# A change to a kernel

A Trainium2 kernel in raw Bass. Each change is traced through the code before it is run; then its result is given, and at the end why.

## The inputs

From the reference program:

~~~python
D_MODEL = 1024
BATCH = 1
SEQ = 512
DEPTH = 2
CHUNK = 64
HGRN_BLOCK = 16
SB_BLOCK = 128
N_EVEN = (DEPTH + 1) // 2
N_ODD = DEPTH // 2
A_HEADS = 4
A_DK = 128
A_DV = 128
A_QK = A_HEADS * A_DK
A_V = A_HEADS * A_DV
B_HEADS = 4
B_HD = 128
B_WIDTH = B_HEADS * B_HD
P_EVEN = 2 * A_QK + 2 * A_V + 3 * B_WIDTH
MIX_EVEN = A_V + B_WIDTH
C_HEADS = 8
C_DQK = 64
C_DV = 128
C_QK = C_HEADS * C_DQK
C_V = C_HEADS * C_DV
C_CONV = 4
P_ODD = 2 * C_QK + 2 * C_V + 2 * C_HEADS
FFN_DIM = 2816
FFN_CONV = 3
EPS = 1e-6
DEPTH_2 = 1
HEAD_DIM = 64
N_HEADS = D_MODEL // HEAD_DIM
N_HEADS_A = N_HEADS // 2
N_HEADS_B = N_HEADS - N_HEADS_A
DILATED_CONFIGS = ((128, 1), (512, 4), (2048, 16))
BLOCK = 128
KV_RANK = D_MODEL // 8
IDX_HEADS = 8
IDX_DIM = 64
IDX_SCALE = (IDX_HEADS * IDX_DIM) ** -0.5
TOPK_MAX = 256
D_FF = -(-8 * D_MODEL // (3 * 256)) * 256
D_IN = sum(SPLITS)
_drawn_inputs = setup_inputs
def setup_inputs(seed=0):
    out = dict(first_inputs(seed))
    for name, value in second_inputs(seed + 1).items():
        if name != "x":
            out[name + "_2"] = value
    return out
def setup_inputs(seed=0):
    import zlib
    import numpy as np
    out = dict(_drawn_inputs(seed))
    spreads = {}
    factors = {'norm_mix_g': 4.187,
     'norm_ffn_g': 4.337,
     'hgrn_norm_g': 7.382,
     'odd_conv_b': 7.48,
     'odd_norm_g': 8.0,
     'ffn_conv_b': 5.152,
     'b_ada_2': 3.361,
     'g_attn_2': 3.771,
     'kv_norm_g_2': 8.0,
     'g_ffn_2': 8.0,
     'g_final_2': 2.791}
    for name, (base, spread) in spreads.items():
        noise = np.random.default_rng([zlib.crc32(name.encode()), seed]).standard_normal(out[name].shape)
        drawn = base * np.exp(spread * noise) if base else spread * noise
        out[name] = jnp.asarray(drawn.astype(out[name].dtype))
    for name, factor in factors.items():
        out[name] = (out[name] * factor).astype(out[name].dtype)
    return out
~~~

## The kernel

This version passes the check below. Parts that the changes do not touch are left out, as marked.

~~~python
from contextlib import ExitStack
import numpy as np
import concourse.bass as bass
from concourse import mybir
F32 = mybir.dt.float32
F32R = mybir.dt.float32r
U8 = mybir.dt.uint8
ALU = mybir.AluOpType
ACT = mybir.ActivationFunctionType
ds = bass.ds
P = 128
D = 1024
T = 512
KT = D // P
# ... lines 15 to 18 left out
CHUNK = 1024
RAW = 2
SPL = 4
TRI = sum(T - P * i for i in range(NTB))
NEG = -1e30
TAKEN = -3e38
TOPK = min(256, T // 4)
# ... lines 26 to 32 stand in the diff
    COL[_name] = NCOL
    NCOL += _n
PHASES = [("even_in", 28, (9, 9, 5, 5)), ("even_out", 8, (2, 2, 2, 2)), ("ffn0", 44, (11, 11, 11, 11)),
          ("down0", 24, (2, 2, 2, 2)), ("odd_in", 24, (4, 4, 4, 4)), ("odd_out", 8, (2, 2, 2, 2)),
          ("ffn1", 44, (11, 11, 11, 11)), ("down1", 24, (2, 2, 2, 2)), ("idx_in", 6, (2, 2, 1, 1)),
          ("attn_in", 16, (5, 5, 3, 3)), ("attn_out", 8, (2, 2, 2, 2)), ("ffn2", 44, (11, 11, 11, 11)),
          ("down2", 24, (2, 2, 2, 2))]
N0, G0 = {}, {}
NCHUNK = 0
_g = (1, 1, 1, 1)
for _name, _n, _u in PHASES:
    N0[_name], G0[_name] = NCHUNK, _g
    NCHUNK += _n
    _g = tuple(a + b for a, b in zip(_g, _u))
ADA_EARLY = 16
# ... lines 48 to 90 left out
    mult = (dist >= 0) * ((dist <= 128).astype(int) + (dist % 4 == 0) + (dist % 16 == 0))
# ... lines 92 to 117 left out
def build(nc, x_in, wstream, adastream, c_in, cols_in, const_in, mask_in, gatew_in, wuk_in, wuv_in, out):
    with ExitStack() as ctx:
# ... lines 120 to 125 left out
        whi = [sb(f"w_hi{s}", [P, CHUNK], F32R) for s in range(SPL)]
        wlo = [sb(f"w_lo{s}", [P, CHUNK], F32R) for s in range(SPL)]
# ... lines 128 to 130 left out
        modv = sb("modv", [P, 144])
        modsum = sb("mod_sums", [P, 4])
        acol = sb("acol", [P, 64 + KT])
# ... lines 134 to 138 left out
        rms = sb("rms", [P, 32])
        rst = sb("rstd", [P, 32])
        work = sb("work", [P, 4, T])
        G = [ctx.enter_context(nc.psum_tensor(f"gemm{i}", [P, T], F32)) for i in range(4)]
        M = [ctx.enter_context(nc.psum_tensor(f"mix{i}", [P, T], F32)) for i in range(4)]
# ... lines 144 to 147 left out
        def col(name, i=0, n=1):
            return cols[:, ds(COL[name] + i, n)]
        with ExitStack() as r:
            Hhi = sb("h_hi", [P, KT, T], F32R, r)
            Hlo = sb("h_lo", [P, KT, T], F32R, r)
            Phi = sb("p_hi", [P, FT, T], F32R, r)
            Plo = sb("p_lo", [P, FT, T], F32R, r)
        with ExitStack() as r:
            sb("a_over_h", [P, 2 * KT * T], F32, r)
            ada_early = sb("a_early", [P, ADA_EARLY, CHUNK], F32, r)
# ... lines 158 to 230 left out
        cols_loaded = sem("cols_loaded")
# ... lines 232 to 235 left out
        ada_first = [sem(f"ada_first{i}") for i in range(KT)]
        ada_loaded = [sem(f"ada_loaded{i}") for i in range(ADA_SLOTS)]
        ada_used = sem("ada_used")
# ... lines 239 to 241 left out
        w_split = sem("w_split")
        pe_done = sem("pe_done")
        gfree = [sem(f"gemm_free{i}") for i in range(4)]
# ... lines 245 to 254 left out
        h_ready = sem("h_tiles")
# ... lines 256 to 263 left out
        def sig(name):
            if name not in S:
                S[name] = sem(name)
            return S[name]
# ... lines 268 to 270 left out
        def early(queue, k):
            queue.dma_start(ada_early[:, 2 * k:2 * k + 2, :], adastream[2 * k:2 * k + 2].rearrange("a p n -> p a n")).then_inc(ada_first[k], 16)
        @block.sync
        def _(sp):
            for m in range(2):
                sp.dma_start(X[:, 2 * m:2 * m + 2, :], x_in[:, 2 * m:2 * m + 2, :]).then_inc(x_loaded[m], 16)
            def ada(a, slot):
                sp.wait_ge(ada_used, a - ADA_SLOTS + 1)
                sp.dma_start(ada_raw[:, slot, :], adastream[ds(a, 1)].rearrange("a p n -> p (a n)")).then_inc(ada_loaded[slot], 16)
            def weights(n, slot, wait):
                if wait:
                    sp.wait_ge(w_split, n - RAW + 1)
# ... lines 283 to 312 left out
            sp.wait_ge(h_ready, KT * 5)
# ... lines 314 to 325 left out
        def _(pool):
            def split_at(n, it, u, wait):
                s = u % SPL
                pool.wait_ge(raw_loaded[u % RAW], 16 * (4 // RAW) * it + 16 * (u // RAW) + 16)
                if wait:
                    pool.wait_ge(pe_done, n - SPL + 1)
                    pool.tensor_tensor(pgate[:], pgate[:], pgate[:], ALU.mult)
                pool.tensor_scalar(whi[s][:], raw[:, u % RAW, :], 1.0, 0.0, ALU.mult, ALU.add).then_inc(w_hi_done, 1)
                pool.wait_ge(w_hi_done, n + 1)
                pool.tensor_tensor(wlo[s][:], raw[:, u % RAW, :], whi[s][:].bitcast(F32), ALU.subtract).then_inc(w_split, 1)
# ... lines 336 to 345 left out
        def _(pe):
            def three(out_ap, w_h, w_l, r_h, r_l, first, last):
                pe.matmul(out_ap, w_h, r_h, start=first, stop=False)
                pe.matmul(out_ap, w_h, r_l, start=False, stop=False)
                return pe.matmul(out_ap, w_l, r_h, start=False, stop=last)
            def tile_chunk(n, s, bank, uses):
                pe.wait_ge(w_split, n + 1)
                pe.wait_ge(gfree[bank], uses)
                for k in range(KT):
                    mm = three(G[bank][:], whi[s][:, k * P:(k + 1) * P], wlo[s][:, k * P:(k + 1) * P],
                               Hhi[:, k, :], Hlo[:, k, :], k == 0, k == KT - 1)
                mm.then_inc(pe_done, 1)
            def token_body(n, s0, uses, between=None):
                for u in range(4):
# ... lines 360 to 362 left out
                    pe.wait_ge(w_split, n + u + 1)
                    for j in range(NTB):
                        if u == 0:
                            pe.wait_ge(gfree[j], uses[j])
# ... lines 367 to 373 left out
                    mm.then_inc(pe_done, 1)
            def first_tiles(phase, fill, count=2, before={}):
                for u in range(count):
                    pe.wait_ge(gfree[u], G0[phase][u])
                for k in range(KT):
                    if k in before:
                        before[k]()
                    pe.wait_ge(h_ready, KT * fill + k + 1)
                    for u in range(count):
                        if k == 0 and u % 2 == 0:
                            pe.wait_ge(w_split, N0[phase] + u + 2)
# ... lines 385 to 387 left out
                        if k == KT - 1:
                            mm.then_inc(pe_done, 1)
            def tiles(phase, bodies, done=0, wide=2):
                if done == 0 and phase in FILL:
                    first_tiles(phase, FILL[phase], wide)
                    for u in range(wide, 4):
                        tile_chunk(N0[phase] + u, (N0[phase] + u) % SPL, u, G0[phase][u])
                    first = 1
                else:
                    first = 0
                if bodies > first:
                    with pe.Fori(first, bodies) as i:
                        for u in range(4):
                            tile_chunk(4 * i + N0[phase] + 4 * done + u, (N0[phase] + u) % SPL, u, i + G0[phase][u] + done)
            def down(phase, p_fill):
                with pe.Fori(0, 2) as i:
                    c = 0
                    for m in range(4):
                        k = 0
                        pe.wait_ge(gfree[m], i + G0[phase][m])
                        for nk in DOWN:
                            pe.wait_ge(w_split, 12 * i + N0[phase] + c + 1)
                            for kk in range(nk):
                                if m == 0:
                                    pe.wait_ge(p_ready, FT * p_fill + k + 1)
                                s = (N0[phase] + c) % SPL
                                mm = three(G[m][:], whi[s][:, kk * P:(kk + 1) * P], wlo[s][:, kk * P:(kk + 1) * P],
                                           Phi[:, k, :], Plo[:, k, :], k == 0, k == FT - 1)
                                k += 1
                            mm.then_inc(pe_done, 1)
# ... lines 418 to 421 left out
            def partial_sums(c0, tile, first, last):
                for j in range(NTB):
                    mm = pe.matmul(normps[:, c0 + j:c0 + j + 1], tile[:, j * P:(j + 1) * P], const("ones")[:, 0:1],
                                   start=first and j == 0, stop=last, skip_group_check=True)
# ... lines 426 to 452 left out
                if r not in (0, 6):
                    keep_warm(WARM[2])
            pe.wait_ge(sig("ones_set"), 1)
            for _ in range(WARM[3]):
                pe.matmul(M[0][:, 0:256], sqacc[:, 0:P], sqacc[:, 0:256], start=True, stop=True)
            pe.wait_ge(sq_added, KT - 1)
# ... lines 459 to 468 stand in the diff
                        pe.wait_ge(gfree[u], G0["even_out"][u])
                    pe.wait_ge(sig("lvl_copied"), 26)
                if h == 1:
                    pe.wait_ge(sig("hgrn_y"), 4)
                if h == 3:
                    pe.wait_ge(sig("stick_evict"), 1)
                for u in range(2):
                    pe.wait_ge(gfree[u], G0["even_in"][u] + (6 + h if h < 2 else 9))
                def product(f, i):
                    return pe.matmul(stick_bank(f, i), PT[:, 4 + f, i * P:(i + 1) * P], PT[:, f, i * P:T],
                                     start=not (i == 3 or (f == 2 and i == 2)), stop=True, skip_group_check=True)
                for i in (0, 1, 3, 2) if h < 2 else (0, 1, 3):
                    mm = product(h, i)
                if h == 2:
                    pe.wait_ge(sig("stick_evict"), 1)
                    pe.wait_ge(gfree[1], G0["even_in"][1] + 9)
# ... lines 485 to 487 left out
            def stick_r(h, tiles_, done):
                pe.wait_ge(sig("stick_p"), h + 1)
                for i in tiles_:
                    w = T - P * i
                    bk = stick_bank(h, i)
                    mm = pe.matmul(bk, const("neg_incl"), PP[h % 2][:, OFF_I[i]:OFF_I[i] + w],
                                   start=False, stop=True, skip_group_check=True)
                    for j in range(i + 1, NTB):
                        wj = T - P * j
                        mm = pe.matmul(bk[:, w - wj:w], const("neg_ones"), PP[h % 2][:, OFF_I[j]:OFF_I[j] + wj],
                                       start=False, stop=True, skip_group_check=True)
# ... lines 499 to 539 left out
            def scan_out(h):
# ... lines 541 to 547 left out
                pe.matmul(o[:, 128:256], v[0], AO8[:, h, 0:128], start=False, stop=False, skip_group_check=True)
                pe.matmul(o[:, 384:512], v[2], AO8[:, h, 128:256], start=False, stop=False, skip_group_check=True)
                for i in range(NTB):
                    mm = pe.matmul(o[:, i * P:(i + 1) * P], v[i], AD[:, h, i * P:(i + 1) * P], start=False, stop=(i == 3), skip_group_check=(i < 3))
# ... lines 552 to 560 left out
                pe.wait_ge(sig("hgrn_inverse"), 1)
                if h == 0:
                    pe.wait_ge(sig("hgrn_copied"), 4)
                if h == 3:
                    pe.wait_ge(sig("hgrn_y"), 1)
                token_rows(M[h % 3], 4 * h).then_inc(sig("hgrn_bc"), 1)
# ... lines 567 to 573 stand in the diff
                tile_chunk(N0["even_in"] + c, c % SPL, c % 4, G0["even_in"][c % 4] + 3)
                level(c - 10)
            token_body(N0["even_in"] + 16, N0["even_in"] + 16, [g + 4 for g in G0["even_in"]],
                       between=lambda u: level(5 + u))
            level(9)
            head_chunk(0)
# ... lines 580 to 611 left out
            pe.wait_ge(h_ready, KT * FILL["even_out"] + 7)
            tiles("even_out", 2)
            norm(1)
            tiles("ffn0", 11)
            down("down0", 0)
            norm(2)
            tiles("odd_in", 2)
            pe.wait_ge(sig("gw_split"), 1)
            for k in range(KT):
                w = slice(GW * k, GW * k + GW)
                mm = three(M[2][0:GW, :], gw_hi[:, w], gw_lo[:, w], Hhi[:, k, :], Hlo[:, k, :], k == 0, k == KT - 1)
            mm.then_inc(sig("gate_mm"), 1)
            with pe.Fori(0, 2) as i:
                token_body(4 * i + N0["odd_in"] + 8, N0["odd_in"] + 8, [i + g + 2 for g in G0["odd_in"]])
# ... lines 626 to 629 left out
            def output_gate(c):
                n = N0["odd_in"] + 16 + c
                pe.wait_ge(w_split, n + 1)
                if c:
                    pe.wait_ge(sig("og_out"), c)
                for k in range(KT):
                    mm = three(M[3][:], whi[n % SPL][:, k * P:(k + 1) * P], wlo[n % SPL][:, k * P:(k + 1) * P],
                               Hhi[:, k, :], Hlo[:, k, :], k == 0, k == KT - 1)
                mm.then_inc(pe_done, 1)
# ... lines 639 to 642 left out
            def mscores(h):
                rows = slice(64 * (h % 2), 64 * (h % 2) + 64)
                if h == 0:
                    for u in range(4):
                        pe.wait_ge(gfree[u], G0["odd_out"][u])
# ... lines 648 to 666 left out
            def mdenominator(h):
                pe.matmul(M[0][32:40, :], head_row(h), work[:, 2 + h % 2, :], start=False, stop=True, tile_position=(0, 32),
                          skip_group_check=True).then_inc(sig("mden"), 1)
            def msquares(h):
                pe.matmul(M[0][0:8, :], head_row(h), sqt[:, h % 2, :], start=False, stop=True, tile_position=(0, 0),
                          skip_group_check=True).then_inc(sig("mss"), 1)
# ... lines 673 to 752 left out
            def index_logits(h):
                rows = slice(64 * (h % 2), 64 * (h % 2) + 64)
                bk = M if h % 2 else G
                if h == 0:
                    for u in range(4):
                        pe.wait_ge(gfree[u], G0["attn_in"][u])
# ... lines 759 to 793 left out
            def scores(p):
                if p == 0:
                    pe.wait_ge(sig("vb_copied"), 4)
                    pe.wait_ge(gfree[3], G0["attn_out"][3])
                else:
                    if p == 4:
                        pe.wait_ge(gfree[1], G0["attn_out"][1])
# ... lines 801 to 813 left out
            def turn(p, pieces):
                for c in pieces:
                    n = 5 * p + c
                    pe.wait_ge(sig("att_p"), 2 * p + (1 if c < 2 else 2))
                    if n < 2:
                        pe.wait_ge(gfree[n], G0["attn_out"][n])
# ... lines 820 to 827 left out
            def values(p):
                if p == 0:
                    pe.wait_ge(gfree[2], G0["attn_out"][2])
                else:
                    pe.wait_ge(h_ready, 56 + p)
# ... lines 833 to 859 left out
        def _(dve):
# ... lines 861 to 863 left out
            def product_sum(w, c, start, total):
                dve.tensor_tensor_reduce(w, w, c, 1.0, start, ALU.mult, ALU.add, total).then_inc(ada_used, 1)
            def ada_chunks(q, turn, us, c):
                if us[0] == 0:
                    dve.wait_ge(mod_added, q - 3)
                for u in us:
                    dve.wait_ge(ada_loaded[u], 16 * turn + 16)
                    product_sum(ada_raw[:, u, :], c, 0.0, modsum[:, u:u + 1])
                if us[-1] == 3:
                    dve.wait_ge(ada_used, 4 * q + 4)
                    dve.tensor_tensor(modv[:, ds(4 * q, 4)], modsum[:], cols[:, ds(4 * q + COL["ada_b"], 4)], ALU.add).then_inc(mod_added, 1)
            C1, C2 = cact[:, 0, :], cact[:, 1, :]
            def residual(n, m, bank, gate):
                dve.wait_ge(pe_done, n + 1)
                dve.scalar_tensor_tensor(out=X[:, ds(m, 1), :].rearrange("p a t -> p (a t)"), in0=G[bank][:], scalar=modv[:, ds(gate + m, 1)],
                                         in1=X[:, ds(m, 1), :].rearrange("p a t -> p (a t)"), op0=ALU.mult, op1=ALU.add).then_inc(gfree[bank], 1)
            def add_square(r, m, slot, first):
# ... lines 881 to 883 left out
                else:
                    dve.wait_ge(sq_added, m + KT * r)
                    ins = dve.tensor_tensor(sqacc[:], sqacc[:], sqt[:, slot, :], ALU.add)
                ins.then_inc(sq_added, 1)
            def inverse_rms(n, src):
                dve.wait_ge(rms_ready, src)
                return dve.reciprocal(rst[:, 0:n], rms[:, 0:n])
# ... lines 891 to 897 left out
            def norm(r, fill, g, shift_scale, first_gain=None):
                rms_n[0] += 1
                a = acol[:, 8 * r:8 * r + 8]
                dve.wait_ge(mod_added, shift_scale[1] // 4 - 1)
                link(dve.scalar_tensor_tensor(out=a, in0=modv[:, shift_scale[1]:shift_scale[1] + 8], scalar=1.0, in1=g,
                                              op0=ALU.add, op1=ALU.mult))
                if first_gain is None:
                    ready(inverse_rms(4, rms_n[0]))
                else:
# ... lines 907 to 909 left out
                    link(dve.tensor_tensor(a, a, first_gain, ALU.mult))
# ... lines 911 to 913 left out
                    link(dve.reciprocal(rst[:, 8:12], rms[:, 8:12]))
# ... lines 915 to 919 left out
                def low(k):
                    dve.wait_ge(hhi_ready, KT * fill + k + 1)
                    b = shift_scale[0] + k
                    dve.scalar_tensor_tensor(out=Hlo[:, k, :], in0=work[:, k % 4, :], scalar=modv[:, b:b + 1],
                                             in1=Hhi[:, k, :].bitcast(F32), op0=ALU.add, op1=ALU.subtract).then_inc(h_ready, 1)
                scaled(0)
                scaled(1)
                for k in range(KT):
                    low(k)
                    if k + 2 < KT:
                        scaled(k + 2)
            for bank in range(4):
# ... lines 932 to 943 stand in the diff
                dve.tensor_tensor(Hlo[:, k, :], work[:, k % 4, :], Hhi[:, k, :].bitcast(F32), ALU.subtract).then_inc(h_ready, 1)
            def first_scaled(k):
                dve.tensor_tensor(XN[:, k, :], X[:, k, :], rstdps[:], ALU.mult).then_inc(sig("first_scaled"), 1)
            for m in range(1, KT):
                dve.wait_ge(sq_ready, m + 1)
                if m > 1:
                    dve.wait_ge(sq_added, m - 1)
# ... lines 951 to 968 stand in the diff
            early_ada(4, 1)
            early_ada(5, 0)
            dve.wait_ge(const_in_sem, 16)
            dve.wait_ge(mask_loaded, 16)
            dve.wait_ge(cact_ready, 2)
            def stick_p(h):
# ... lines 975 to 977 left out
                for b, (part, bank) in enumerate(stick_parts(h)):
                    if h == 2 and b == 2:
                        dve.wait_ge(sig("stick_abs"), 1)
                    ins = dve.scalar_tensor_tensor(out=PP[h % 2][:, part], in0=bank, scalar=0.0, in1=E1[h % 3][:, part],
                                                   op0=ALU.max, op1=ALU.add)
# ... lines 983 to 985 left out
                    ins = dve.tensor_tensor(PP[h % 2][:, o], PP[h % 2][:, o], const("after"), ALU.mult)
# ... lines 987 to 1025 left out
            for L in range(1, 10):
# ... lines 1027 to 1032 left out
                else:
                    dve.wait_ge(sig("kp_init"), 1)
                    dve.memset(rms[:, 31:32], 0.0).then_inc(sig("lvl_qk"), 1)
# ... lines 1036 to 1045 left out
            dve.reciprocal(rst[:, 0:16], rms[:, 0:16]).then_inc(sig("hgrn_inverse"), 1)
# ... lines 1047 to 1058 left out
            def stick_low(k, src):
                dve.wait_ge(hhi_ready, KT * 1 + k + 1)
                dve.tensor_tensor(Hlo[:, k, :], src, Hhi[:, k, :].bitcast(F32), ALU.subtract).then_inc(h_ready, 1)
# ... lines 1062 to 1091 left out
            def add_square_prev(r, m):
                dve.wait_ge(sq_ready, KT * r + m + 1)
                dve.wait_ge(sq_added, KT * r + m)
                dve.tensor_tensor(sqacc[:], sqacc[:], sqt[:, m % 2, :], ALU.add).then_inc(sq_added, 1)
# ... lines 1096 to 1100 left out
            def ffn(phase, f, conv, group=None, turn=0, c=None, groups=11):
                def bodies(begin, end, ada):
                    with dve.Fori(begin, end) as i:
                        for jj in range(2):
# ... lines 1105 to 1107 left out
                            if conv is not None:
                                dve.wait_ge(y_ready, 2 * i + FT * f + jj + 1)
                                dve.scalar_tensor_tensor(out=y[:, 1:T], in0=G[2 * jj][:, 0:T - 1], scalar=cols[:, ds(2 * i + conv + FT + jj, 1)],
                                                         in1=y[:, 1:T], op0=ALU.mult, op1=ALU.add).then_inc(sig("tap"), 1)
                                dve.wait_ge(sig("tap"), 2 * i + FT * f + jj + 1)
                                dve.scalar_tensor_tensor(out=y[:, 2:T], in0=G[2 * jj][:, 0:T - 2], scalar=cols[:, ds(2 * i + conv + jj, 1)],
                                                         in1=y[:, 2:T], op0=ALU.mult, op1=ALU.add).then_inc(gfree[2 * jj], 1)
                            dve.wait_ge(z_ready, 2 * i + FT * f + jj + 1)
                            dve.wait_ge(pe_done, 4 * i + N0[phase] + 2 * jj + 2)
                            dve.tensor_tensor(work[:, 2 + jj, :], y, G[2 * jj + 1][:], ALU.mult).then_inc(gfree[2 * jj + 1], 1)
# ... lines 1118 to 1126 left out
            def down(phase, r, gate, group=None, turn=0, gain=False):
# ... lines 1128 to 1131 left out
                for i in range(2):
                    for m in range(4):
# ... lines 1134 to 1139 left out
                        if gain and 4 * i + m < KT - 1:
                            dve.wait_ge(gsq_ready, 4 * i + m + 1)
                            dve.wait_ge(gsq_added, 4 * i + m + 1)
                            dve.tensor_tensor(work[:, 2, :], work[:, 2, :], work[:, m % 2, :], ALU.add).then_inc(gsq_added, 1)
# ... lines 1144 to 1151 left out
            with dve.Fori(0, 2) as i:
                link.inside(i, 8)
                for u in range(4):
                    y = QK[:, ds(4 * i + u, 1), :].rearrange("p a t -> p (a t)")
                    dve.wait_ge(sig("oy"), 4 * i + u + 1)
                    for tap in range(3):
# ... lines 1158 to 1162 left out
                        else:
                            ins.then_inc(gfree[u], 1)
            link.left(2, 8)
            dve.wait_ge(sig("gate_copied"), 1)
            dve.tensor_scalar(GF[:], GF[:], cols[0:8, COL["gate_b"] + 1:COL["gate_b"] + 2], None, ALU.add).then_inc(sig("gate_bias"), 1)
# ... lines 1168 to 1174 left out
            dve.tensor_tensor(GE[:], GM, GB[:], ALU.add).then_inc(sig("gate_m"), 1)
# ... lines 1176 to 1208 left out
            def mweight_sum(h):
# ... lines 1210 to 1214 left out
                dve.tensor_tensor(total[:, 3 * P:T], total[:, 3 * P:T], w[:, OFF_I[3]:OFF_I[3] + P], ALU.add).then_inc(sig("mwsum"), 1)
# ... lines 1216 to 1223 left out
            def early_variances():
# ... lines 1225 to 1228 left out
                dve.tensor_tensor(GB[0:n, :], GB[0:n, :], GA[0:n, :], ALU.add).then_inc(sig("mvar"), 1)
# ... lines 1230 to 1232 left out
            def last_variances():
# ... lines 1234 to 1238 left out
                dve.tensor_tensor(low, sums[:, :, 0:8], low, ALU.add).then_inc(sig("mvar"), 1)
                dve.wait_ge(sig("mrms"), 2)
                dve.reciprocal(rms[:], rst[:]).then_inc(sig("minv_cols"), 1)
# ... lines 1242 to 1247 left out
            def split_head(h):
                dve.wait_ge(hhi_ready, KT * 4 + h + 1)
                dve.tensor_tensor(Hlo[:, h, :], NUM[:, h, :], Hhi[:, h, :].bitcast(F32), ALU.subtract).then_inc(h_ready, 1)
# ... lines 1251 to 1321 left out
            dve.tensor_scalar(T2[:, 5, :], T2[:, 5, :], col("kv_g"), None, ALU.mult).then_inc(sig("ckv_n"), 1)
# ... lines 1323 to 1327 left out
            def bias(g):
                if g < 8:
                    dve.scalar_tensor_tensor(out=BI[:, g % 4, 0:T], in0=DL[:, 0:T], scalar=-SLOPE_A[g], in1=DL[:, T:2 * T],
                                             op0=ALU.mult, op1=ALU.add).then_inc(sig("att_b"), 1)
# ... lines 1332 to 1357 left out
            def pair_low(k):
                dve.wait_ge(hhi_ready, KT * 7 + k + 1)
                dve.tensor_tensor(Hlo[:, k, :], G[2][:], Hhi[:, k, :].bitcast(F32), ALU.subtract).then_inc(h_ready, 1)
# ... lines 1361 to 1382 left out
            norm(6, 8, col("g_ffn", 0, 8), (120, 128))
            ffn("ffn2", 2, None)
            down("down2", 6, 136)
            normed_x(7, col("g_final", 0, 8))
        @block.scalar
        def _(act):
# ... lines 1389 to 1393 left out
            def norm(r, fill, shift, table=None):
                nrm[0] += 1
                act.wait_ge(norm_sum, nrm[0])
                act.activation(rms[:, 0:4], normps[:, 0:4], ACT.Sqrt, bias=col("eps"), scale=1.0 / D).then_inc(rms_ready, 1)
# ... lines 1398 to 1400 left out
            def high_tiles(shift):
                for k in range(KT):
                    act.wait_ge(t_ready, scaled[0] + k + 1)
                    act.activation(Hhi[:, k, :], work[:, k % 4, :], ACT.Identity, bias=modv[:, shift + k:shift + k + 1]).then_inc(hhi_ready, 1)
# ... lines 1405 to 1407 left out
                act.dma_start(X[:, 2 * m:2 * m + 2, :], x_in[:, 2 * m:2 * m + 2, :]).then_inc(x_loaded[m], 16)
            act.dma_start(cols[:], cols_in).then_inc(cols_loaded, 16)
            act.dma_start(cst[:], const_in[:, 0:CST["dist"]]).then_inc(const_in_sem, 16)
            act.wait_ge(c_loaded[0], 16)
            act.activation(cact[:, 0, :], cact[:, 0, :], ACT.Silu).then_inc(cact_ready, 1)
            for m in range(KT):
# ... lines 1414 to 1423 stand in the diff
            for k in range(KT):
                act.wait_ge(sig("first_gain"), k + 1)
                act.wait_ge(sig("first_scaled"), k + 1)
                if k >= 4:
                    act.wait_ge(h_ready, k - 3)
                link(act.activation(work[:, k % 4, :], XN[:, k, :], ACT.Identity, scale=acol[:, k:k + 1], bias=modv[:, k:k + 1]))
                act.activation(Hhi[:, k, :], work[:, k % 4, :], ACT.Copy).then_inc(hhi_ready, 1)
            act.wait_ge(c_loaded[1], 16)
            act.activation(cact[:, 1, :], cact[:, 1, :], ACT.Silu).then_inc(cact_ready, 1)
            def empty(c, tile, scale=1.0):
                act.wait_ge(pe_done, N0["even_in"] + c + 1)
                act.activation(PT[:, tile, :], G[c % 4][:], ACT.Copy, scale=scale).then_inc(gfree[c % 4], 1)
            for c in range(8):
                empty(c, 8 + c)
            for u in range(4):
                act.wait_ge(gfree[u], G0["even_in"][u] + 2)
# ... lines 1440 to 1442 left out
            act.activation(rms[:, 30:31], cols[:, 0:1], ACT.Copy).then_inc(sig("lvl_qk"), 1)
            act.activation(KP, KK[:], ACT.Copy).then_inc(sig("kp_init"), 1)
            def tokens(i, c):
                act.wait_ge(pe_done, N0["even_in"] + c)
                for j in range(4):
                    act.activation(VT[:, i, j, :], G[j][:], ACT.Copy).then_inc(gfree[j], 1)
            def head_tile(c):
                act.wait_ge(pe_done, N0["even_in"] + 20 + c + 1)
                act.activation(PT[:, c // 2 + 4 * (c % 2), :], G[c % 2][:], ACT.Copy, scale=1.0 if c % 2 else float(P) ** -0.5).then_inc(gfree[c % 2], 1)
# ... lines 1452 to 1489 left out
            for u in range(4):
                act.wait_ge(gfree[u], G0["even_in"][u] + 4)
            link(act.activation(PT[:, 16:20, :], PT[:, 16:20, :], ACT.Silu))
# ... lines 1493 to 1506 left out
            act.activation(rms[:, 0:16], M[1][:, 0:16], ACT.Sqrt, bias=col("eps"), scale=1.0 / P).then_inc(sig("hgrn_rms"), 1)
# ... lines 1508 to 1516 left out
            def stick_high(k, src):
                act.activation(Hhi[:, k, :], src, ACT.Copy).then_inc(hhi_ready, 1)
# ... lines 1519 to 1536 left out
            def squares(r, phase, gain=None):
                act.preload_act_table(ACT.Sqrt)
                with act.Fori(0, 2) as i:
                    for u in range(4):
                        act.wait_ge(gfree[u], i + G0[phase][u] + 1)
# ... lines 1542 to 1549 left out
            def ffn(phase, f, taps, bias):
                with act.Fori(0, 11) as i:
                    for jj in range(2):
                        y = work[:, jj, :]
                        j = 2 * i + jj
                        act.wait_ge(pe_done, 4 * i + N0[phase] + 2 * jj + 1)
                        act.wait_ge(gfree[2 * jj + 1], i + G0[phase][2 * jj + 1])
                        if taps is not None:
                            act.activation(y, G[2 * jj][:], ACT.Identity, bias=cols[:, ds(j + bias, 1)],
                                           scale=cols[:, ds(j + taps + 2 * FT, 1)]).then_inc(y_ready, 1)
                            act.wait_ge(gfree[2 * jj], i + G0[phase][2 * jj] + 1)
                            act.activation(y, y, ACT.Gelu_apprx_tanh).then_inc(z_ready, 1)
                        else:
                            act.activation(y, G[2 * jj][:], ACT.Silu).then_inc(z_ready, 1)
                            act.wait_ge(z_ready, j + FT * f + 1)
                            act.activation(rms[:, 30 + jj:31 + jj], y[:, 0:1], ACT.Copy).then_inc(gfree[2 * jj], 1)
                        act.wait_ge(gfree[2 * jj + 1], i + G0[phase][2 * jj + 1] + 1)
# ... lines 1567 to 1569 left out
            act.wait_ge(pe_done, N0["odd_in"])
# ... lines 1571 to 1574 left out
            with act.Fori(0, 2) as i:
                for u in range(4):
                    c = 4 * i + u
                    y = QK[:, ds(c, 1), :].rearrange("p a t -> p (a t)")
                    act.wait_ge(pe_done, c + N0["odd_in"] + 1)
                    act.activation(y, G[u][:], ACT.Identity, bias=cols[:, ds(c + COL["oconv_b"], 1)],
                                   scale=cols[:, ds(c + COL["oconv_w"] + 24, 1)]).then_inc(sig("oy"), 1)
            for u in range(4):
                act.wait_ge(gfree[u], G0["odd_in"][u] + 2)
            for c in range(8):
                act.activation(QK[:, c, :], QK[:, c, :], ACT.Silu).then_inc(sig("qk_silu"), 1)
# ... lines 1586 to 1595 left out
            with act.Fori(0, 2) as i:
                act.wait_ge(pe_done, 4 * i + N0["odd_in"] + 12)
                for j in range(4):
                    act.activation(OV[:, j, ds(512 * i, 512)], G[j][:], ACT.Copy).then_inc(gfree[j], 1)
# ... lines 1600 to 1608 left out
            def gate_out(c):
                act.wait_ge(pe_done, N0["odd_in"] + 16 + c + 1)
# ... lines 1611 to 1626 left out
            def head_high(h):
                act.wait_ge(sig("mixo"), h + 1)
                act.activation(Hhi[:, h, :], NUM[:, h, :], ACT.Copy).then_inc(hhi_ready, 1)
# ... lines 1630 to 1656 left out
            act.wait_ge(pe_done, N0["idx_in"])
# ... lines 1658 to 1660 left out
            def root():
                nrm[0] += 1
                act.wait_ge(norm_sum, nrm[0])
                act.activation(rms[:, 0:4], normps[:, 0:4], ACT.Sqrt, bias=col("eps"), scale=1.0 / D).then_inc(rms_ready, 1)
            root()
            act.wait_ge(sig("second_mean"), 1)
            act.activation(rms[:, 8:12], rst[:, 4:8], ACT.Sqrt, bias=col("eps"), scale=1.0 / D).then_inc(rms_ready, 1)
            high_tiles(96)
            for c in range(6):
                act.wait_ge(pe_done, N0["idx_in"] + c + 1)
                if c == 5:
                    link(act.activation(sqt[:, 0, :], G[1][:], ACT.Square))
                if c == 4:
                    act.activation(T2[0:64, 4, :], G[0][0:64, :], ACT.Copy)
                    act.activation(T2[64:128, 4, :], G[0][0:64, :], ACT.Copy)
                    act.activation(wirow, G[0][64:72, :], ACT.Copy, scale=IDX_SCALE).then_inc(gfree[0], 1)
                else:
                    act.activation(T2[:, c, :], G[c % 4][:], ACT.Copy).then_inc(gfree[c % 4], 1)
            act.activation(rms[:, 30:31], cols[:, 0:1], ACT.Copy).then_inc(sig("ckv_sq"), 1)
# ... lines 1680 to 1691 left out
            act.activation(rms[:, 0:4], normps[:, 0:4], ACT.Sqrt, bias=col("eps"), scale=1.0 / P).then_inc(rms_ready, 1)
            def evict(chunk, bank, tile, scale=1.0):
                act.wait_ge(pe_done, N0["attn_in"] + chunk + 1)
                act.activation(T2[:, tile, :], G[bank][:], ACT.Copy, scale=scale).then_inc(gfree[bank], 1)
# ... lines 1696 to 1705 left out
            act.wait_ge(pe_done, N0["attn_in"] + 12)
            for j in range(4):
                act.activation(VA[:, j, :], G[j][:], ACT.Copy).then_inc(gfree[j], 1)
# ... lines 1709 to 1728 left out
            def pair_high(k):
                act.wait_ge(sig("att_o0"), k + 1)
                act.wait_ge(sig("att_o1"), k + 1)
                act.activation(Hhi[:, k, :], G[2][:], ACT.Copy).then_inc(hhi_ready, 1)
# ... lines 1733 to 1744 left out
            norm(5, 8, 120, ACT.Silu)
# ... lines 1746 to 1749 left out
def tile_chunks(w):
    m = w.shape[1] // 128
    return w.reshape(8, 128, m, 128).transpose(2, 1, 0, 3).reshape(m, 128, 1024)
def token_chunks(w):
    g = w.shape[1] // 512
    return w.reshape(4, 2, 128, g, 512).transpose(3, 0, 2, 1, 4).reshape(4 * g, 128, 1024)
def down_chunks(w):
    t = w.reshape(FT, 128, 8, 128).transpose(2, 1, 0, 3)
    out = np.zeros((8, 3, 128, 8, 128), w.dtype)
    out[:, 0], out[:, 1], out[:, 2, :, :6] = t[:, :, 0:8], t[:, :, 8:16], t[:, :, 16:22]
    return out.reshape(24, 128, 1024)
def pair_tiles(w):
    return w.reshape(D, 2, FT, 128).transpose(0, 2, 1, 3).reshape(D, 2 * FF)
def prepare(i):
# ... lines 1764 to 1773 left out
              tile_chunks(i["odd_w_out"][0]), tile_chunks(pair_tiles(i["ffn_w_in"][1])), down_chunks(i["ffn_w_out"][1]),
              tile_chunks(np.concatenate([qi, ki, wi, np.zeros((D, 56), b.dtype), ckv, b_qa, b_ka], 1)), token_chunks(b_va), tile_chunks(b_qb),
              tile_chunks(i["w_out_2"][0]), tile_chunks(pair_tiles(i["w_gu_2"][0])), down_chunks(i["w_down_2"][0])]
    wstream = np.concatenate(chunks, 0)
    assert wstream.shape[0] == NCHUNK
    def ada(a):
# ... lines 1780 to 1785 stand in the diff
        v = np.asarray(v, np.float32).reshape(-1, 128).T
        cols[:, COL[name]:COL[name] + v.shape[1]] = v
    put("ada_b", np.concatenate([i["ada_b"].reshape(-1), i["b_ada_2"].reshape(-1)]))
    put("norm_mix_g", i["norm_mix_g"]); put("norm_ffn_g", i["norm_ffn_g"]); put("hgrn_g", i["hgrn_norm_g"])
# ... lines 1790 to 1795 stand in the diff
    c, m = constants()
    def small(w_):
        n = w_.shape[1]
        return np.ascontiguousarray(w_.reshape(8, 128, n).transpose(1, 0, 2).reshape(128, 8 * n))
    gates = np.zeros((D, GW), o.dtype)
    gates[:, 0:8], gates[:, 32:40] = o[:, 3072:3080], o[:, 3080:3088]
    return {
        "x_in": np.ascontiguousarray(i["x"][0].T.reshape(8, 128, 512).transpose(1, 0, 2)),
        "wstream": wstream, "adastream": adastream, "c_in": np.ascontiguousarray(np.broadcast_to(crow, (128, 2, 1024))), "cols_in": cols, "const_in": c, "mask_in": m,
        "gatew_in": small(gates),
        "wuk_in": np.ascontiguousarray(i["w_uk_2"][0].reshape(4, 128, 128).transpose(2, 0, 1)),
        "wuv_in": np.ascontiguousarray(i["w_uv_2"][0].transpose(1, 0, 2).reshape(128, 512)),
    }
def kernel(**inputs):
# ... lines 1810 to 1817 left out
    return np.ascontiguousarray(result.transpose(1, 0, 2).reshape(D, T).T.reshape(1, T, D))
~~~

## The check

Each version is built for the chip and then run in the instruction-level simulator with its race detector on. The run must end, and the outputs must be finite and agree with the reference within bounds. A version can fail by a data race, a semaphore race, a deadlock, NaN or inf, wrong values, a read of memory that it has not written, or a refusal by the build. The simulator fills memory that was never written with NaN and refuses most reads of bytes that still belong to an earlier tile.

## Change 1, to the kernel above

~~~diff
--- before.py
+++ after.py
@@ -26,7 +26,7 @@
 N_HEADS = 16
 COLS = [("ada_b", 144), ("norm_mix_g", 16), ("norm_ffn_g", 16), ("hgrn_g", 4),
         ("oconv_w", 32), ("oconv_b", 8), ("onorm_g", 8), ("fconv_w", 132), ("fconv_b", 44),
-        ("final_g", 8), ("g_attn", 8), ("kv_g", 1), ("g_ffn", 8), ("g_final", 8), ("eps", 1), ("gate_b", 2)]
+        ("final_g", 8), ("g_attn", 8), ("kv_g", 1), ("g_ffn", 8), ("g_final", 8), ("eps", 1), ("gate_b", 2), ("c_col", 8)]
 COL = {}
 NCOL = 0
 for _name, _n in COLS:
@@ -459,10 +459,43 @@
             for j in range(NTB):
                 mm = pe.matmul(normps[:, j:j + 1], XN[:, 0, j * P:(j + 1) * P], sqacc[:, 0:1], start=j == 0, stop=True, skip_group_check=True)
             mm.then_inc(norm_sum, 1)
+            def scale_sums(k):
+                pe.wait_ge(ada_first[k], 16)
+                if k == 0:
+                    pe.wait_ge(sig("c_cols"), 1)
+                if k >= 2:
+                    pe.wait_ge(sig("first_gain"), k - 1)
+                for b in range(KT):
+                    mm = pe.matmul(M[1 - k % 2][:, k:k + 1], ada_early[:, 2 * k + 1, b * P:(b + 1) * P], rms[:, 16 + b:17 + b],
+                                   start=b == 0, stop=b == KT - 1, skip_group_check=True)
+                    if b == KT - 2:
+                        mm.then_inc(ada_used, 1)
+                mm.then_inc(sig("first_scale"), 1)
+            def opening_tiles():
+                n = N0["even_in"]
+                for u in range(4):
+                    pe.wait_ge(gfree[u], G0["even_in"][u])
+                for ks, us in ((range(4), (0, 1)), (range(4), (2, 3)), (range(4, KT), (0, 1, 2, 3))):
+                    for k in ks:
+                        if us[0] == 0 and k + 2 < KT and k != 4:
+                            scale_sums(k + 2)
+                        if us[0] == 2 and k == 2:
+                            scale_sums(6)
+                        pe.wait_ge(h_ready, k + 1)
+                        for u in us:
+                            if k == 0 and u % 2 == 0:
+                                pe.wait_ge(w_split, n + u + 2)
+                            s = (n + u) % SPL
+                            mm = three(G[u][:], whi[s][:, k * P:(k + 1) * P], wlo[s][:, k * P:(k + 1) * P],
+                                       Hhi[:, k, :], Hlo[:, k, :], k == 0, k == KT - 1)
+                            if k == KT - 1:
+                                mm.then_inc(pe_done, 1)
+            scale_sums(0)
             pe.wait_ge(const_in_sem, 16)
             bc[0] += 1
             bcast(rstdps, bc[0])
             keep_warm(WARM[2])
+            scale_sums(1)
             def stick_z(h):
                 if h == 0:
                     for u in (2, 3):
@@ -567,7 +600,9 @@
             def head_chunk(c):
                 n = N0["even_in"] + 20 + c
                 tile_chunk(n, n % SPL, c % 2, G0["even_in"][c % 2] + 5 + c // 2)
-            tiles("even_in", 2, wide=4)
+            opening_tiles()
+            for u in range(4):
+                tile_chunk(N0["even_in"] + 4 + u, u % SPL, u, 1 + G0["even_in"][u])
             token_body(N0["even_in"] + 8, N0["even_in"] + 8, [g + 2 for g in G0["even_in"]],
                        between=lambda u: level(u - 2) if u >= 2 else None)
             for c in range(12, 16):
@@ -932,12 +967,12 @@
                 dve.memset(rms[:, bank:bank + 1], 0.0).then_inc(gfree[bank], 1)
             dve.memset(sqacc[:], 1.0).then_inc(sig("ones_set"), 1)
             dve.memset(modsum[:], 0.0).then_inc(mod_added, 1)
-            def first_modulation(k):
+            def first_shift(k):
                 dve.wait_ge(ada_first[k], 16)
-                for u, m in ((0, k), (1, KT + k)):
-                    product_sum(ada_early[:, 2 * k + u, :], C1, col("ada_b", m), modv[:, m:m + 1])
-                dve.wait_ge(ada_used, 2 * k + 2)
-                dve.scalar_tensor_tensor(out=acol[:, k:k + 1], in0=modv[:, KT + k:KT + k + 1], scalar=1.0,
+                product_sum(ada_early[:, 2 * k, :], C1, col("ada_b", k), modv[:, k:k + 1])
+            def first_gain(k):
+                dve.wait_ge(sig("first_scale"), k + 1)
+                dve.scalar_tensor_tensor(out=acol[:, k:k + 1], in0=M[1 - k % 2][:, k:k + 1], scalar=rms[:, 24 + k:25 + k],
                                          in1=col("norm_mix_g", k), op0=ALU.add, op1=ALU.mult).then_inc(sig("first_gain"), 1)
             def first_low(k):
                 dve.wait_ge(hhi_ready, k + 1)
@@ -951,18 +986,22 @@
                 dve.tensor_tensor(XN[:, 0, :], XN[:, 0, :], XN[:, m, :], ALU.add).then_inc(sq_added, 1)
             dve.wait_ge(cact_ready, 1)
             dve.wait_ge(cols_loaded, 16)
-            first_modulation(0)
+            link(dve.tensor_scalar(rms[:, 24:32], col("ada_b", KT, KT), 1.0, None, ALU.add))
+            first_shift(0)
             rms_n[0] += 1
             ready(inverse_rms(4, rms_n[0]))
-            first_modulation(1)
+            first_gain(0)
             spread()
             first_scaled(0)
+            first_shift(1)
+            first_gain(1)
             first_scaled(1)
             for k in range(KT):
+                first_low(k)
                 if k + 2 < KT:
-                    first_modulation(k + 2)
+                    first_shift(k + 2)
+                    first_gain(k + 2)
                     first_scaled(k + 2)
-                first_low(k)
             def early_ada(q, half):
                 ada_chunks(q, q - 4, range(2 * half, 2 * half + 2), C1)
             early_ada(4, 0)
@@ -1414,10 +1453,11 @@
                 if m % 2 == 0:
                     act.wait_ge(x_loaded[m // 2], 16)
                 act.activation(XN[:, m, :], X[:, m, :], ACT.Square).then_inc(sq_ready, 1)
+            act.wait_ge(cols_loaded, 16)
+            act.activation(rms[:, 16:24], col("c_col", 0, 8), ACT.Silu).then_inc(sig("c_cols"), 1)
             act.preload_act_table(ACT.Sqrt)
             act.dma_start(masks[:].rearrange("p m f -> p (m f)"), mask_in).then_inc(mask_loaded, 16)
             act.dma_start(cact[:, 1, :], c_in[:, 1, :]).then_inc(c_loaded[1], 16)
-            act.wait_ge(cols_loaded, 16)
             nrm[0] += 1
             act.wait_ge(norm_sum, nrm[0])
             act.activation(rms[:, 0:4], normps[:, 0:4], ACT.Sqrt, bias=col("eps"), scale=1.0 / D).then_inc(rms_ready, 1)
@@ -1780,6 +1820,9 @@
         return a.T.reshape(48, 128, 1024)
     adastream = np.concatenate([ada(i["ada_w"][0]), ada(i["ada_w"][1]), ada(i["w_ada_2"][0])], 0)
     adastream[0:16] = adastream[0:16].reshape(2, 8, 128, 1024).transpose(1, 0, 2, 3).reshape(16, 128, 1024)
+    for k in range(8):
+        w = i["ada_w"][0][:, 1024 + 128 * k:1152 + 128 * k]
+        adastream[2 * k + 1] = w.reshape(8, 128, 128).transpose(1, 0, 2).reshape(128, 1024)
     crow = np.stack([i["c"].reshape(1024), i["c_2"].reshape(1024)])
     cols = np.zeros((128, NCOL), np.float32)
     def put(name, v):
@@ -1790,6 +1833,7 @@
     put("oconv_w", i["odd_conv_w"]); put("oconv_b", i["odd_conv_b"]); put("onorm_g", i["odd_norm_g"])
     put("fconv_w", i["ffn_conv_w"]); put("fconv_b", i["ffn_conv_b"]); put("final_g", i["final_g"])
     put("g_attn", i["g_attn_2"]); put("kv_g", i["kv_norm_g_2"]); put("g_ffn", i["g_ffn_2"]); put("g_final", i["g_final_2"])
+    put("c_col", i["c"])
     cols[:, COL["eps"]] = EPS
     cols[0:8, COL["gate_b"]] = i["odd_gate_b"][0, 0:8]
     cols[0:8, COL["gate_b"] + 1] = i["odd_gate_b"][0, 8:16]
~~~

### Trace

1. Hunks in order.
- COLS gains `c_col`, 8 columns, so NCOL and `cols` grow by 32 bytes per partition.
- PE gains `scale_sums(k)`, which reads `ada_early[:, 2k+1]` and `rms[:, 16:24]`, writes `M[1 - k % 2][:, k]`, and increments `ada_used` and `first_scale`. `opening_tiles` is new too. Calls to `scale_sums(0)` and `scale_sums(1)` surround the rstd broadcast.
- `tiles("even_in", 2, wide=4)` becomes `opening_tiles()` plus four `tile_chunk` calls.
- DVE splits `first_modulation` into `first_shift` and `first_gain`, fills `rms[:, 24:32]`, and moves `first_low(k)` earlier.
- ACT writes `rms[:, 16:24]`, signals `c_cols`, and waits on `cols_loaded` earlier.
- The host relays `adastream[2k+1]` and puts `c_col`.

2. Host layout. `w.reshape(8, 128, 128).transpose(1, 0, 2)` places weight row 128b+p, output m, at [p, 128b+m]. `put("c_col", i["c"])` places c[128b+p] at column b. `matmul(out, lhsT, rhs)` then gives the sum over p for each output m, and eight b values cover 1024. The gain is (sum + (1 + ada_b)) * g, since `rms[:, 24+k]` holds ada_b[8+k] + 1. The old value was (sum + ada_b + 1) * g, so the arithmetic agrees. Scale chunk k is at 2k+1 after the old interleave, so the replaced slot is right.

3. Operands. PE reads fp32 SBUF on both sides and writes a [128, 1] fp32 column in PSUM. DVE `first_gain` has one PSUM tensor input, an SBUF pointer scalar and an SBUF tensor. This is legal: the Trainium skill's PSUM page allows one PSUM tensor input.

4. First read of `rms[:, 16:24]`: ACT writes it after `cols_loaded` and increments `c_cols`; PE waits `c_cols` at k = 0. `rms[:, 24:32]` is written by DVE through `link`, whose body is left out. The next printed overwrite of `rms[:, 30:31]` is on ACT after `empty(0..7)`, hence after pe_done and h_ready 8, which follows `first_gain(7)`. No conflict there.

5. Do PE and DVE collide in M? k=0 is M[1], k=1 is M[0], k=2 is M[1] after `first_gain >= 1`, k=3 is M[0] after `first_gain >= 2`, and k=7 is M[0] after `first_gain >= 6`. Each bank is reused only after its previous column has been read. The printed warm-up matmuls write M[0], before column 1. The banks of `normps`, `rstdps` and `keep_warm` are left out. Level matmuls follow h_ready 8, which follows `first_gain(7)`.

6. Can the four-way order deadlock? DVE `first_gain(0)` needs `scale_sums(0)`, issued before the broadcast. `first_gain(1)` follows `spread()` and needs `scale_sums(1)`, issued after it. In pass (0, 1), k=0 issues sums 2 before h_ready 1; DVE does low(0), shift 2, gain 2. k=3 issues sums 5 after `first_gain >= 4`, which comes after low(1). In pass (2, 3), k=2 issues sums 6 after `first_gain >= 5`, which follows low(2). Pass 3, k=5, issues sums 7 after `first_gain >= 6`, before h_ready 6. DVE then does low(5) and gain 7. Every wait has its producer ahead of it.

7. Weights: pass (0, 1) waits w_split 2, pass (2, 3) waits w_split 4. Slots 0..3 stay until pe_done increments in order u = 0..3. The next chunks are 4+u, slot u, `1 + G0`, as the old Fori(1, 2) gave.

8. Removed wait: `dve.wait_ge(ada_used, 2 * k + 2)`. It covered modv read by DVE; DVE no longer reads it there. ACT reads `modv[:, k]` after `first_gain`, which DVE issues after `first_shift(k)`. The VectorE queue is strict FIFO, and the intervening `first_scale` wait does not itself prove the shift complete. Elsewhere ACT's `T2[0:64, 4]` writes lean on a later instruction's increment as well, but step 8 rests on the FIFO engine only. No failure is shown.

9. `ada_used` counts. Formerly DVE alone made 16 increments. Now DVE makes 8 in `first_shift` and PE makes 8 at `b == KT - 2`. The total of 16 is right, and DVE's `wait_ge(ada_used, 4 * q + 4)` at q=4 asks for 20, reached only by all.

10. Does any other wait ask for an intermediate value? Sync has `sp.wait_ge(ada_used, a - ADA_SLOTS + 1)`. `ada_chunks` uses slots 0..3 with `ada_loaded[u]`, which suggests ADA_SLOTS = 4. The first streamed chunk is 16, so the waits run 13, 14, 15, 16.

11. Which increment is the 13th? After gain 5 the count is at least 12. DVE `first_shift(6)` waits only `ada_first[6]` after its own queue. PE `scale_sums(6)` waits `first_gain >= 5`, and `scale_sums(7)` waits `first_gain >= 6`. Neither waits on shift 6, and shift 6 waits on neither. The 13th can therefore be DVE's shift 6 or PE's sums 6. The 14th can be either of these or sums 7. The 15th can be shift 7 or sums 7.

12. Is that closed by something earlier on sync? If `ada(16)` followed `weights(6)`, whose wait is w_split 5, then pool's chunk 4 would have waited pe_done 1, which follows h_ready 8 and orders all 16 increments. The sync order is in left-out lines. DVE runs `early_ada(4, 0)` directly after the first lows, which favours an early `ada(16)`. Elsewhere the code orders mixed increments deliberately: `dve.wait_ge(sig("kp_init"), 1)` stands before DVE's `lvl_qk` increment. `ada_used` has no such line for shift 6 against sums 6.

13. Weighing. Values, deadlock and bank use close on the printed lines, apart from unseen bank names. The remaining fault is one semaphore raised by two unordered engines while sync waits on intermediate counts 13 to 15. It would be met first, in the opening tiles. The forecast is a semaphore race on `ada_used`, with real doubt because the position of `ada(16)` on sync is not printed.

Verdict before the run: it fails with a semaphore race (chance of passing: 43 in 100).

### Result

The version failed with a semaphore race.

~~~text
SemaphoreRace: SP (I-9775) waits for semaphore $124 ada_used >= 13, which can be met by DVE (I-9960) (incremented it to 1), PE (I-660) (incremented it to 2), DVE (I-9961) (incremented it to 3), PE (I-679) (incremented it to 4), PE (I-693) (incremented it to 5), DVE (I-9962) (incremented it to 6), DVE (I-9963) (incremented it to 7), PE (I-711) (incremented it to 8), DVE (I-9964) (incremented it to 9), PE (I-728) (incremented it to 10), DVE (I-9965) (incremented it to 11), PE (I-745) (incremented it to 12), DVE (I-9966) (incremented it to 13) and also by DVE (I-9960) (incremented it to 1), PE (I-660) (incremented it to 2), DVE (I-9961) (incremented it to 3), PE (I-679) (incremented it to 4), PE (I-693) (incremented it to 5), DVE (I-9962) (incremented it to 6), DVE (I-9963) (incremented it to 7), PE (I-711) (incremented it to 8), DVE (I-9964) (incremented it to 9), PE (I-728) (incremented i
~~~

## Trying a fix

Step 11 found it: SP (I-9775) waits for 13. The first listed set ends in DVE (I-9966), the seventh shift, after six PE increments through I-745; the second set is cut. Shift 6 and sums 6 need an order.

~~~diff
--- before.py
+++ after.py
@@ -467,4 +467,6 @@
                     pe.wait_ge(sig("first_gain"), k - 1)
                 for b in range(KT):
+                    if b == KT - 2:
+                        pe.wait_ge(ada_used, 2 * k + 1)
                     mm = pe.matmul(M[1 - k % 2][:, k:k + 1], ada_early[:, 2 * k + 1, b * P:(b + 1) * P], rms[:, 16 + b:17 + b],
                                    start=b == 0, stop=b == KT - 1, skip_group_check=True)
~~~

PE's increment k now follows shift k, and shift k + 1 already follows `first_gain(k)`, which waits for the sums. The increments alternate and still total 16. The wait also places `modv[:, k]` before ACT's read. Each awaited shift precedes the gain that needs its sums, so no printed cycle arises. The unseen banks of `normps` and `rstdps`, or another fault behind this one, remain the main risk. Chance of passing: 83 in 100.

The patched version passed the check.

The pass confirms that a fixed order of increments cures the race, with more order than the counts need: waits at k = 6 and 7 would serve, since gain 5 already follows the first 12. No run tested this alone. PE's last two matmuls of each `scale_sums(k)` lose their overlap with `first_shift(k)`. In return, ACT's read of `modv[:, k]` no longer rests on queue order. The patched version was not run on a chip.

## Why change 1 failed

For a wait for at least a count, an increment outside the counted ones is safe when it is ordered after the wait or after all the increments counted; here shift 6 and sums 6 had neither order. That comes from how such a wait works. Before the change DVE alone made the first 16 increments, in queue order, so every count named one fixed set. Whether a chip would be harmed is unclear: the placement of `ada_raw` against `ada_early` is not printed.

The trace in hindsight. Steps 9 to 11 decided it.

Step 11 is incomplete in two lists. "The 13th can therefore be DVE's shift 6 or PE's sums 6" omits shift 5: shifts 0 to 4 and sums 0 to 6 can make 12 first. "The 15th can be shift 7 or sums 7" omits shift 6, after sums 6 and 7 make 13 and 14. The patched version orders these cases too, since sums k now follow shift k.

Step 10 inferred ADA_SLOTS = 4; the message's `>= 13` fits a = 16. Step 12 left open where `ada(16)` stands on sync; the reported race shows that no gate ordered all 16 increments ahead of that wait. The bank doubt of step 5 rested on left-out lines; the patched version passed without a change of banks.

To carry over. When part of one engine's work moves to another and keeps raising the same semaphore, list every wait on an intermediate count and check that one fixed set of increments reaches it; a correct total is not enough.
